# RoPE kernel: the row-range branch of `load` and `store` is selected by `n == 2`, and the sync-queue loop into `probe` is cut to one two-row transfer

A Trainium2 kernel in Tile, reviewed for correctness before it was run.

## The reference

~~~python
import numpy as np
def setup_inputs():
    batch, seq_len, num_heads, head_dim = (8, 2048, 16, 64)
    return {'x': np.random.randn(batch, seq_len, num_heads, head_dim).astype(np.float32), 'cos': np.random.randn(seq_len, head_dim // 2).astype(np.float32), 'sin': np.random.randn(seq_len, head_dim // 2).astype(np.float32)}
def reference(x: np.ndarray, cos: np.ndarray, sin: np.ndarray) -> np.ndarray:
    head_dim = x.shape[-1]
    x1 = x[..., :head_dim // 2].copy()
    x2 = x[..., head_dim // 2:].copy()
    cos = cos[None, :, None, :].copy()
    sin = sin[None, :, None, :].copy()
    out1 = x1 * cos - x2 * sin
    out2 = x1 * sin + x2 * cos
    return np.concatenate([out1, out2], axis=-1).astype(np.float32)
import numpy as _np_drawn
_drawn = setup_inputs
def setup_inputs():
    _np_drawn.random.seed(165775339)
    return _drawn()
~~~

## The kernel before

This version passed the check below.

~~~python
from contextlib import ExitStack
import concourse.bass as bass
import concourse.tile as tile
from concourse import bass_utils, mybir
from concourse._compat import with_exitstack
@with_exitstack
def tile_rope_apply_kernel(
    ctx: ExitStack,
    tc: tile.TileContext,
    x: bass.AP,
    cos: bass.AP,
    sin: bass.AP,
    out: bass.AP,
):
    nc = tc.nc
    f16 = mybir.dt.float16
    f32 = mybir.dt.float32
    B, S, H, D = x.shape
    Dh = D // 2
    P = nc.NUM_PARTITIONS
    J = S // P
    NBUF = 5
    const_pool = ctx.enter_context(tc.tile_pool(name="rope_const", bufs=1))
    io_pool = ctx.enter_context(tc.tile_pool(name="rope_io", bufs=1))
    tmp_pool = ctx.enter_context(tc.tile_pool(name="rope_tmp", bufs=1))
    JA = 2
    head = const_pool.tile([P, JA, H, D], f32)
    x0 = x[0].rearrange("(p j) h d -> p j (h d)", j=J)
    sin_f = const_pool.tile([P, J, Dh], f32)
    cos_f = const_pool.tile([P, J, Dh], f32)
    cos_h = const_pool.tile([P, J, Dh], f16)
    sin_h = const_pool.tile([P, J, D], f16)
    nc.sync.dma_start(out=sin_f, in_=sin.rearrange("(p j) d -> p j d", j=J))
    nc.sync.dma_start(
        out=head.rearrange("p j h d -> p (j h d)"),
        in_=x0[:, 0:JA, :].rearrange("p j f -> p (j f)"),
    )
    nc.sync.dma_start(out=cos_f, in_=cos.rearrange("(p j) d -> p j d", j=J))
    buf = io_pool.tile([P, NBUF, J, H, D], f16)
    ring = []
    def in_ring(dma):
        if ring:
            tc.add_manual_dep(
                dma.ins,
                ring[-1].ins.name,
                mybir.DependencyInfo(mybir.DependencyClass.NoSync, mybir.DependencyReason.DATA),
                reason="order of the ring",
            )
        ring.append(dma)
        return dma
    def load(b, n=1):
        k = b % NBUF
        if n == 3:
            j0 = JA if b == 0 else 0
            dst = buf[:, k, j0:J, :, :].rearrange("p j h d -> p (j h d)")
            src = x[b].rearrange("(p j) h d -> p j (h d)", j=J)[:, j0:J, :].rearrange("p j f -> p (j f)")
        else:
            dst = buf[:, k : k + n, :, :, :].rearrange("p b j h d -> p b (j h d)")
            src = x[b : b + n].rearrange("b (p j) h d -> p b (j h d)", j=J)
        in_ring(nc.gpsimd.dma_start(out=dst, in_=src))
    def store(b, n=1, j0=0, j1=J):
        k = b % NBUF
        if n == 3:
            src = buf[:, k, j0:j1, :, :].rearrange("p j h d -> p (j h d)")
            dst = out[b].rearrange("(p j) h d -> p j (h d)", j=J)[:, j0:j1, :].rearrange("p j f -> p (j f)")
        else:
            src = buf[:, k : k + n, :, :, :].rearrange("p b j h d -> p b (j h d)")
            dst = out[b : b + n].rearrange("b (p j) h d -> p b (j h d)", j=J)
        return in_ring(nc.gpsimd.dma_start(out=dst, in_=src))
    def rotate(b, j0=0, j1=J):
        v = tmp_pool.tile([P, J, H, D], f16)
        n = j1 - j0
        js = slice(j0, j1)
        xt = buf[:, b % NBUF, js, :, :]
        shape = [P, n, H, 2, Dh]
        sin_b = sin_h[:, js, :].rearrange("p j (e d) -> p j e d", e=2).unsqueeze(2).to_broadcast(shape)
        cos_b = cos_h[:, js, :].unsqueeze(2).to_broadcast([P, n, 2 * H, Dh])
        xe = xt.rearrange("p j h (e d) -> p j h e d", e=2)
        nc.vector.tensor_mul(
            out=v[:, js, :, :].rearrange("p j h (e d) -> p j h e d", e=2),
            in0=xe[:, :, :, ::-1, :],
            in1=sin_b,
        )
        xw = xt.rearrange("p j h (e d) -> p j (h e) d", d=Dh)
        nc.vector.tensor_mul(out=xw, in0=xw, in1=cos_b)
        xa = xt.rearrange("p j h d -> p (j h d)")
        nc.vector.tensor_add(out=xa, in0=xa, in1=v[:, js, :, :].rearrange("p j h d -> p (j h d)"))
    load(0)
    load(1)
    nc.scalar.copy(out=sin_h[:, :, Dh:D], in_=sin_f)
    nc.scalar.mul(out=sin_h[:, :, 0:Dh], in_=sin_f, mul=-1.0)
    nc.scalar.copy(
        out=buf[:, 0, 0:JA, :, :].rearrange("p j h d -> p (j h d)"),
        in_=head.rearrange("p j h d -> p (j h d)"),
    )
    nc.scalar.copy(out=cos_h, in_=cos_f)
    rotate(0, 0, JA)
    store(0, 1, 0, 1)
    load(2, 2)
    load(4)
    rotate(0, JA, J)
    store(0, 1, 1, J)
    rotate(1)
    early = store(1)
    rotate(2)
    store(2)
    load(5, 2)
    load(7)
    rotate(3)
    rotate(4)
    store(3, 2)
    rotate(5)
    rotate(6)
    store(5, 2)
    rotate(7)
    gate = store(7, 1, 0, 9)
    store(7, 1, 9, J - JA)
    probe = const_pool.tile([16, 128], f32)
    for n in range(3, 17):
        d = nc.sync.dma_start(out=probe[0:n, :], in_=sin.rearrange("(p j) d -> p (j d)", j=J)[0:n, 0:128])
        if n == 3:
            tc.add_manual_dep(
                d.ins,
                early.ins.name,
                mybir.DependencyInfo(mybir.DependencyClass.Sync, mybir.DependencyReason.DATA),
                reason="behind this part",
            )
    last = buf[:, 7 % NBUF, J - JA : J, :, :].rearrange("p j h d -> p (j h d)")
    dst = out[B - 1].rearrange("(p j) h d -> p j (h d)", j=J)[:, J - JA : J, :].rearrange("p j f -> p (j f)")
    nc.scalar.copy(out=head.rearrange("p j h d -> p (j h d)"), in_=last)
    end = nc.sync.dma_start(out=dst, in_=head.rearrange("p j h d -> p (j h d)"))
    tc.add_manual_dep(
        end.ins,
        gate.ins.name,
        mybir.DependencyInfo(mybir.DependencyClass.Sync, mybir.DependencyReason.DATA),
        reason="the last rows go out behind this part",
    )
_INS = ['x', 'cos', 'sin']
_OUTS = [((8, 2048, 16, 64), 'float32')]
def kernel(**inputs):
    import numpy as _np
    import concourse.bacc as _bacc
    import concourse.tile as _tile
    from concourse import mybir as _mybir
    from concourse.bass_utils import run_bass_kernel_spmd as _run
    nc = _bacc.Bacc("TRN2", target_bir_lowering=False, num_devices=1)
    arrays, args = {}, []
    for name in _INS:
        a = _np.ascontiguousarray(inputs[name])
        if a.dtype.kind in "iu":
            a = a.astype(_np.int64)
        arrays[f"in_{name}_dram"] = a
        args.append(nc.dram_tensor(f"in_{name}_dram", a.shape, _mybir.dt.from_np(a.dtype), kind="ExternalInput").ap())
    for i, (shape, dtype) in enumerate(_OUTS):
        dt = _mybir.dt.from_np(_np.dtype(dtype))
        args.append(nc.dram_tensor(f"out_{i}_dram", shape, dt, kind="ExternalOutput").ap())
    with _tile.TileContext(nc) as tc:
        tile_rope_apply_kernel(tc, *args)
    r = _run(nc, [arrays], core_ids=[0])
    got = tuple(r.results[0][f"out_{i}_dram"] for i in range(len(_OUTS)))
    return got[0]
~~~

## The change

The kernel applies rotary embedding to eight batches through a five-slot fp16 buffer, casting on GpSimd DMAs and doing three VectorE operations per `rotate` call. This edit sends calls with `n == 2` through the branch that addresses one batch with a row range, in both `load` and `store`. It also replaces the fourteen small sync-queue reads of `sin` with a single two-partition read, still ordered behind the store called `early`.

~~~diff
--- before.py
+++ after.py
@@ -49,9 +49,9 @@
         ring.append(dma)
         return dma
     def load(b, n=1):
         k = b % NBUF
-        if n == 3:
+        if n == 2:
             j0 = JA if b == 0 else 0
             dst = buf[:, k, j0:J, :, :].rearrange("p j h d -> p (j h d)")
             src = x[b].rearrange("(p j) h d -> p j (h d)", j=J)[:, j0:J, :].rearrange("p j f -> p (j f)")
         else:
@@ -59,9 +59,9 @@
             src = x[b : b + n].rearrange("b (p j) h d -> p b (j h d)", j=J)
         in_ring(nc.gpsimd.dma_start(out=dst, in_=src))
     def store(b, n=1, j0=0, j1=J):
         k = b % NBUF
-        if n == 3:
+        if n == 2:
             src = buf[:, k, j0:j1, :, :].rearrange("p j h d -> p (j h d)")
             dst = out[b].rearrange("(p j) h d -> p j (h d)", j=J)[:, j0:j1, :].rearrange("p j f -> p (j f)")
         else:
             src = buf[:, k : k + n, :, :, :].rearrange("p b j h d -> p b (j h d)")
@@ -115,11 +115,11 @@
     rotate(7)
     gate = store(7, 1, 0, 9)
     store(7, 1, 9, J - JA)
     probe = const_pool.tile([16, 128], f32)
-    for n in range(3, 17):
+    for n in range(2, 3):
         d = nc.sync.dma_start(out=probe[0:n, :], in_=sin.rearrange("(p j) d -> p (j d)", j=J)[0:n, 0:128])
-        if n == 3:
+        if n == 2:
             tc.add_manual_dep(
                 d.ins,
                 early.ins.name,
                 mybir.DependencyInfo(mybir.DependencyClass.Sync, mybir.DependencyReason.DATA),
~~~

## The check

The check is the build for the chip, then a run in the instruction-level simulator with its race detector on. The run must end, and the outputs must be finite and agree with the reference within bounds. The ways it can end:

A. it passes
B. a data race: two accesses to the same memory (SBUF, PSUM or DRAM) that nothing orders
C. a semaphore race: a wait that different increments can meet, or an increment or clear that is not ordered with a wait and can change what the wait sees
D. deadlock or hang: instructions wait on each other for ever, whether the build finds the cycle, the simulator stops, or the run times out
E. NaN or inf turns up in an output or on the way
F. wrong values: finite, but they differ from the reference by more than the check allows
G. a read of memory that was never written or still holds another tile's data, or an access out of bounds
H. the build refuses the kernel: no space, an operand or instruction that the hardware rules do not allow, or a check of the builder such as low-precision accumulation
I. the chip stops the program with an error

## The review, before the run

The riskiest edit is the branch condition, so each call is traced with its real arguments.

**Loads.** The calls are `load(0)`, `load(1)`, `load(2, 2)`, `load(4)`, `load(5, 2)` and `load(7)`. Before, no call had `n == 3`, so all of them took the `else` branch, which moves `buf[:, k : k + n, ...]`. Now the two calls with `n == 2` take the first branch. Its destination is `buf[:, k, j0:J, :, :]` and its source is `x[b]`, so it moves exactly one batch.
- `load(2, 2)` fills slot 2 with `x[2]`. Slot 3 receives nothing.
- `load(5, 2)` fills slot 0 with `x[5]`. Slot 1 keeps the already rotated batch 1.

No other line loads batch 3 or batch 6.

**Reader of slot 3.** `rotate(3)` takes `xt = buf[:, 3, ...]` and its first `nc.vector.tensor_mul` reads `xe[:, :, :, ::-1, :]`. Slots 0, 1, 2 and 4 have been written by DMA; slot 3 has had no writer at all. `buf` is one tile in a `bufs=1` pool, allocated once, so these bytes do not belong to an earlier tile. They hold the simulator's NaN fill. The product in `v` is NaN, the in-place multiply by `cos_b` is NaN, and so is the sum. `store(3, 2)` then sends slot 3 to `out[3]`.

**Other value faults.** `rotate(6)` rotates batch 1 a second time in slot 1, giving finite but wrong data. `store(3, 2)` no longer writes `out[4]`, and `store(5, 2)` no longer writes `out[6]`; no other line writes either one. These would fail a comparison, but the slot 3 read comes first.

**Shapes in the new path.** `j0 = 0` for b = 2 and b = 5, so both sides are [128, 16384]. The store defaults `j0=0, j1=J` give the same shape. Nothing for the builder to refuse.

**Single-batch calls.** `store(0, 1, 0, 1)` and the two stores of batch 7 still take `else` and ignore `j0, j1`, as before. They write whole batches repeatedly, and the last write carries the rotated rows. Unchanged from the passing version.

**Probe loop.** `range(2, 3)` issues one DMA of `probe[0:2, :]` from a [2, 128] slice. The guard `n == 2` matches, so the sync dependency on `early` is still made. `probe` has no reader. `end` keeps its dependency on `gate`, and Tile supplies the rest. Nothing needs the fourteen earlier transfers for correctness.

**Slot reuse.** `load(5, 2)` overwrites slot 0 after the stores of batch 0, and `load(7)` overwrites slot 2 after `store(2)`. `rotate(6)` writes slot 1 after `store(1)` has read it. All are regions of one tracked tile. The narrower transfers remove accesses and add no unordered pair.

**Deadlock.** The ring order remains load 0, load 1, store 0, load 2, load 4, store 0, store 1, store 2, load 5, load 7, then stores 3, 5, 7, 7. Each store waits for vector work on data requested earlier in the ring, except that slot 3 has no load to wait for. There is no cycle.

**Space.** Bytes per partition are 163840 for `buf`, 32768 for `v`, 8192 for `head`, 4096 for the fp32 tables, 3072 for the fp16 tables and 512 for `probe`, 212480 in all. The Trainium skill's "SBUF — State Buffer" page gives about 208 KiB usable, which is 212992. It fits and is unchanged.

**Casts.** fp32 to fp16 transfers stay on `nc.gpsimd`, the queue that can cast. fp16 precision is as in the passing version.

**Least trusted place.** The first `tensor_mul` of `rotate(3)`. The remaining doubt is whether the tool reports the NaN or the unwritten read behind it. Since never-written memory is filled with NaN rather than refused, NaN is the likelier report.

Chances: A 1%, B 2%, C 1%, D 1%, E 62%, F 6%, G 25%, H 1%, I 1%.

Forecast: E

## The result

The version read memory that it had not written, or went out of bounds.

~~~text
RuntimeError: Attempt to read data for sbuf tensor buf_72 (id: 11) accessed memory that's uninitialized
~~~

## The repair

A later version passed the same check. Against the failing version:

~~~diff
--- before.py
+++ after.py
@@ -13,128 +13,94 @@
     out: bass.AP,
 ):
     nc = tc.nc
-    f16 = mybir.dt.float16
     f32 = mybir.dt.float32
     B, S, H, D = x.shape
     Dh = D // 2
     P = nc.NUM_PARTITIONS
     J = S // P
+    R = 8
+    C = 4
+    HALVES = J // R
+    NP = B * HALVES
     NBUF = 5
     const_pool = ctx.enter_context(tc.tile_pool(name="rope_const", bufs=1))
     io_pool = ctx.enter_context(tc.tile_pool(name="rope_io", bufs=1))
-    tmp_pool = ctx.enter_context(tc.tile_pool(name="rope_tmp", bufs=1))
-    JA = 2
-    head = const_pool.tile([P, JA, H, D], f32)
-    x0 = x[0].rearrange("(p j) h d -> p j (h d)", j=J)
+    tmp_pool = ctx.enter_context(tc.tile_pool(name="rope_tmp", bufs=2))
+    ps_pool = ctx.enter_context(tc.tile_pool(name="rope_ps", bufs=1, space=bass.MemoryType.PSUM))
+    psv_pool = ctx.enter_context(tc.tile_pool(name="rope_psv", bufs=1, space=bass.MemoryType.PSUM))
     sin_f = const_pool.tile([P, J, Dh], f32)
     cos_f = const_pool.tile([P, J, Dh], f32)
-    cos_h = const_pool.tile([P, J, Dh], f16)
-    sin_h = const_pool.tile([P, J, D], f16)
-    nc.sync.dma_start(out=sin_f, in_=sin.rearrange("(p j) d -> p j d", j=J))
-    nc.sync.dma_start(
-        out=head.rearrange("p j h d -> p (j h d)"),
-        in_=x0[:, 0:JA, :].rearrange("p j f -> p (j f)"),
-    )
-    nc.sync.dma_start(out=cos_f, in_=cos.rearrange("(p j) d -> p j d", j=J))
-    buf = io_pool.tile([P, NBUF, J, H, D], f16)
-    ring = []
-    def in_ring(dma):
-        if ring:
-            tc.add_manual_dep(
-                dma.ins,
-                ring[-1].ins.name,
-                mybir.DependencyInfo(mybir.DependencyClass.NoSync, mybir.DependencyReason.DATA),
-                reason="order of the ring",
+    sin_p = ps_pool.tile([P, J, D], f32)
+    cos_p = ps_pool.tile([P, J, Dh], f32)
+    buf = io_pool.tile([P, NBUF, R, H, D], f32)
+    def rows(t, p, r0, r1):
+        b, j0 = p // HALVES, (p % HALVES) * R
+        return t[b].rearrange("(p j) h d -> p j (h d)", j=J)[:, j0 + r0 : j0 + r1, :].rearrange("p j f -> p (j f)")
+    def flat(t):
+        return t.rearrange("p j h d -> p (j h d)")
+    def load(p, r0=0, r1=R):
+        nc.sync.dma_start(out=flat(buf[:, p % NBUF, r0:r1, :, :]), in_=rows(x, p, r0, r1))
+    def store(p, r0=0, r1=R):
+        nc.scalar.dma_start(out=rows(out, p, r0, r1), in_=flat(buf[:, p % NBUF, r0:r1, :, :]))
+    def rotate(p, r0, r1, on_vector=0):
+        n = r1 - r0
+        j0 = (p % HALVES) * R + r0
+        js = slice(j0, j0 + n)
+        xt = buf[:, p % NBUF, r0:r1, :, :]
+        rev = xt.rearrange("p j h (e d) -> p j h e d", e=2)[:, :, :, ::-1, :]
+        sin_b = sin_p[:, js, :].rearrange("p j (e d) -> p j e d", e=2).unsqueeze(2).to_broadcast([P, n, H, 2, Dh])
+        cos_b = cos_p[:, js, :].unsqueeze(2).to_broadcast([P, n, 2 * H, Dh])
+        m = n - on_vector
+        if m:
+            v = tmp_pool.tile([P, C, H, D], f32)
+            nc.vector.tensor_mul(
+                out=v[:, 0:m, :, :].rearrange("p j h (e d) -> p j h e d", e=2),
+                in0=rev[:, 0:m, :, :, :],
+                in1=sin_b[:, 0:m, :, :, :],
             )
-        ring.append(dma)
-        return dma
-    def load(b, n=1):
-        k = b % NBUF
-        if n == 2:
-            j0 = JA if b == 0 else 0
-            dst = buf[:, k, j0:J, :, :].rearrange("p j h d -> p (j h d)")
-            src = x[b].rearrange("(p j) h d -> p j (h d)", j=J)[:, j0:J, :].rearrange("p j f -> p (j f)")
-        else:
-            dst = buf[:, k : k + n, :, :, :].rearrange("p b j h d -> p b (j h d)")
-            src = x[b : b + n].rearrange("b (p j) h d -> p b (j h d)", j=J)
-        in_ring(nc.gpsimd.dma_start(out=dst, in_=src))
-    def store(b, n=1, j0=0, j1=J):
-        k = b % NBUF
-        if n == 2:
-            src = buf[:, k, j0:j1, :, :].rearrange("p j h d -> p (j h d)")
-            dst = out[b].rearrange("(p j) h d -> p j (h d)", j=J)[:, j0:j1, :].rearrange("p j f -> p (j f)")
-        else:
-            src = buf[:, k : k + n, :, :, :].rearrange("p b j h d -> p b (j h d)")
-            dst = out[b : b + n].rearrange("b (p j) h d -> p b (j h d)", j=J)
-        return in_ring(nc.gpsimd.dma_start(out=dst, in_=src))
-    def rotate(b, j0=0, j1=J):
-        v = tmp_pool.tile([P, J, H, D], f16)
-        n = j1 - j0
-        js = slice(j0, j1)
-        xt = buf[:, b % NBUF, js, :, :]
-        shape = [P, n, H, 2, Dh]
-        sin_b = sin_h[:, js, :].rearrange("p j (e d) -> p j e d", e=2).unsqueeze(2).to_broadcast(shape)
-        cos_b = cos_h[:, js, :].unsqueeze(2).to_broadcast([P, n, 2 * H, Dh])
-        xe = xt.rearrange("p j h (e d) -> p j h e d", e=2)
-        nc.vector.tensor_mul(
-            out=v[:, js, :, :].rearrange("p j h (e d) -> p j h e d", e=2),
-            in0=xe[:, :, :, ::-1, :],
-            in1=sin_b,
-        )
+        if on_vector:
+            w = psv_pool.tile([P, 2, H, D], f32)
+            nc.vector.tensor_mul(
+                out=w[:, 0:on_vector, :, :].rearrange("p j h (e d) -> p j h e d", e=2),
+                in0=rev[:, m:n, :, :, :],
+                in1=sin_b[:, m:n, :, :, :],
+            )
         xw = xt.rearrange("p j h (e d) -> p j (h e) d", d=Dh)
         nc.vector.tensor_mul(out=xw, in0=xw, in1=cos_b)
-        xa = xt.rearrange("p j h d -> p (j h d)")
-        nc.vector.tensor_add(out=xa, in0=xa, in1=v[:, js, :, :].rearrange("p j h d -> p (j h d)"))
-    load(0)
-    load(1)
-    nc.scalar.copy(out=sin_h[:, :, Dh:D], in_=sin_f)
-    nc.scalar.mul(out=sin_h[:, :, 0:Dh], in_=sin_f, mul=-1.0)
-    nc.scalar.copy(
-        out=buf[:, 0, 0:JA, :, :].rearrange("p j h d -> p (j h d)"),
-        in_=head.rearrange("p j h d -> p (j h d)"),
-    )
-    nc.scalar.copy(out=cos_h, in_=cos_f)
-    rotate(0, 0, JA)
-    store(0, 1, 0, 1)
-    load(2, 2)
-    load(4)
-    rotate(0, JA, J)
-    store(0, 1, 1, J)
-    rotate(1)
-    early = store(1)
-    rotate(2)
-    store(2)
-    load(5, 2)
-    load(7)
-    rotate(3)
-    rotate(4)
-    store(3, 2)
-    rotate(5)
-    rotate(6)
-    store(5, 2)
-    rotate(7)
-    gate = store(7, 1, 0, 9)
-    store(7, 1, 9, J - JA)
-    probe = const_pool.tile([16, 128], f32)
-    for n in range(2, 3):
-        d = nc.sync.dma_start(out=probe[0:n, :], in_=sin.rearrange("(p j) d -> p (j d)", j=J)[0:n, 0:128])
-        if n == 2:
-            tc.add_manual_dep(
-                d.ins,
-                early.ins.name,
-                mybir.DependencyInfo(mybir.DependencyClass.Sync, mybir.DependencyReason.DATA),
-                reason="behind this part",
-            )
-    last = buf[:, 7 % NBUF, J - JA : J, :, :].rearrange("p j h d -> p (j h d)")
-    dst = out[B - 1].rearrange("(p j) h d -> p j (h d)", j=J)[:, J - JA : J, :].rearrange("p j f -> p (j f)")
-    nc.scalar.copy(out=head.rearrange("p j h d -> p (j h d)"), in_=last)
-    end = nc.sync.dma_start(out=dst, in_=head.rearrange("p j h d -> p (j h d)"))
-    tc.add_manual_dep(
-        end.ins,
-        gate.ins.name,
-        mybir.DependencyInfo(mybir.DependencyClass.Sync, mybir.DependencyReason.DATA),
-        reason="the last rows go out behind this part",
-    )
+        if on_vector:
+            xa = flat(xt[:, m:n, :, :])
+            nc.vector.tensor_add(out=xa, in0=xa, in1=flat(w[:, 0:on_vector, :, :]))
+        if m:
+            xa = flat(xt[:, 0:m, :, :])
+            nc.gpsimd.tensor_add(out=xa, in0=xa, in1=flat(v[:, 0:m, :, :]))
+    nc.sync.dma_start(out=sin_f, in_=sin.rearrange("(p j) d -> p j d", j=J))
+    load(0, 0, 2)
+    nc.sync.dma_start(out=cos_f, in_=cos.rearrange("(p j) d -> p j d", j=J))
+    load(0, 2, R)
+    for p in range(1, NBUF):
+        load(p)
+    nc.scalar.copy(out=sin_p[:, :, Dh:D], in_=sin_f)
+    nc.scalar.mul(out=sin_p[:, :, 0:Dh], in_=sin_f, mul=-1.0)
+    nc.scalar.copy(out=cos_p, in_=cos_f)
+    for p in range(NP):
+        if p == 0:
+            rotate(p, 0, 2)
+            rotate(p, 2, 4)
+            rotate(p, 4, 8)
+            store(p)
+        elif p == NP - 1:
+            rotate(p, 0, 4, 1)
+            store(p, 0, 4)
+            rotate(p, 4, 6, 1)
+            store(p, 4, 6)
+            rotate(p, 6, 8, 2)
+            store(p, 6, 8)
+        else:
+            rotate(p, 0, 4)
+            rotate(p, 4, 8, p % 2)
+            store(p)
+        if p + NBUF < NP:
+            load(p + NBUF)
 _INS = ['x', 'cos', 'sin']
 _OUTS = [((8, 2048, 16, 64), 'float32')]
 def kernel(**inputs):
~~~

## Which parts matter

Each of these was run through the same check:

- only the part of the repair at lines 22 to 22 (from `NBUF = 5`) of the failing version: read memory that it had not written, or went out of bounds, as before
- the repair without its part at lines 16 to 16 (from `f16 = mybir.dt.float16`) of the failing version: passed the check

## Why

The cause is `if n == 2:` in `load`, where the earlier version had `if n == 3:`. The branch it guards handles one batch. It writes `buf[:, k, j0:J, :, :]` from `x[b]` and never uses `n`. The `else` branch uses `buf[:, k : k + n, :, :, :]` and `x[b : b + n]`. In the version that passed, no call used `n == 3`, so every load took `else`.

After the edit, two loads change. `load(2, 2)` has `k = 2 % 5 = 2` and fills slot 2 with batch 2 only. `load(5, 2)` has `k = 0` and fills slot 0 with batch 5 only. The remaining loads are `load(0)`, `load(1)`, `load(4)` and `load(7)`, for slots 0, 1, 4 and 2. No DMA ever writes slot 3.

`rotate(3)` takes `buf[:, b % NBUF, js, :, :]` with `3 % 5 = 3`. Its first `nc.vector.tensor_mul` reads `in0=xe[:, :, :, ::-1, :]`, which is slot 3. The only compute writes to that slot come later in the same `rotate`. The read therefore meets bytes with no writer, and the simulator reports "Attempt to read data for sbuf tensor buf_72 (id: 11) accessed memory that's uninitialized".

The message names the tensor but not the slot or the instruction. Slot 3 follows by elimination, because the other four slots are filled by DMA before their first reader.

Two further faults lie behind this one and were not reached:
- Slot 1 still holds rotated batch 1 when `rotate(6)` runs, because batch 6 is never read from `x`.
- In `store`, the same condition makes `store(3, 2)` and `store(5, 2)` send one batch each, so nothing writes `out[4]` or `out[6]`.

The repair replaces the whole data path. It cuts the work into 16 pieces (`NP = B * HALVES`), and `load(p)` moves exactly one piece. Pieces 0 to 4 come from the two `load(0, ...)` calls and `for p in range(1, NBUF):`. Pieces 5 to 15 come from `if p + NBUF < NP:` followed by `load(p + NBUF)`. Every piece is written before its `rotate`, and each is stored whole or in parts that cover all eight rows. This cures the fault rather than silencing the check.

The runs of parts settle little. The part at `NBUF = 5`, which adds the constants, fails as before when applied alone. The part at `f16` is not needed, since the repair passes without it. No run isolates the new `load`; that step rests on reading. By the same reading, the fp32 buffer, the PSUM tables, the GpSimd add and the queue choice do not bear on the missing load.

The smallest repair would put `n == 3` back in both `load` and `store` and leave the shortened probe loop alone (not run in that combination). Restoring only `load` should remove this message but leave `out[4]` and `out[6]` unwritten (not run). The probe loop has no reader of `probe`, and the message names `buf`, but no run tested that loop alone.

## On a chip

It would do harm on a chip as well: `out[3]` would be computed from whatever bytes lay in slot 3, batch 6 from an already rotated batch 1, and `out[4]` and `out[6]` would never be stored. This rests on the code; nothing shown says what those bytes would hold or that the chip would report anything.

## The review in hindsight

The review found the fault exactly. It traced `load(2, 2)` into the one-batch branch, said that slot 3 "has had no writer at all", and named the first `tensor_mul` of `rotate(3)` as the least trusted place. It then chose E, with G at 25%.

The step that went wrong is "Since never-written memory is filled with NaN rather than refused, NaN is the likelier report." That assumed a filled read is allowed to proceed and that only its result is noticed. The run stopped at the read itself, under an uninitialized-memory message. The earlier sentence tracing NaN through the product, the in-place multiply and the sum describes events the run did not reach.

The kernel's code cannot show which report the tool gives. The code did show that the unwritten read comes before any NaN product, and the check lists a read of never-written memory as its own outcome. Asking which of the two comes first in the machine's order would have favoured G. The review's remarks on batch 6 and on `out[4]` and `out[6]` follow from the code, and the run stopped before it could confirm them.

## What to carry to other kernels

When a branch condition changes, list every call with its actual arguments and see which calls move to the other branch. A branch that was dead in the passing version was not tested by that version's run, and here it ignored the count it was selected by.

For a ring of slots in one tile, write down which slots each load fills and compare them with the slots each reader takes. In this run, a read of never-written SBUF was reported as uninitialized at the read, so the unwritten read itself can be what is reported, before any NaN it would produce.
